# A change to a kernel

A Trainium2 kernel in raw Bass. Each change is traced through the code before it is run; then its result is given, and at the end why.

## The inputs

From the reference program:

~~~python
D_MODEL = 1024
BATCH = 1
SEQ = 512
DEPTH = 1
DA_HEADS = 8
DA_HEAD_DIM = 64
DA_V_DIM = 2 * DA_HEAD_DIM
DA_QK_WIDTH = DA_HEADS * 2 * DA_HEAD_DIM
DA_V_WIDTH = DA_HEADS * DA_V_DIM
DA_Q_BLOCK = 128
SSD_D_INNER = 2 * D_MODEL
SSD_HEAD_DIM = 64
SSD_HEADS = SSD_D_INNER // SSD_HEAD_DIM
SSD_GROUPS = 4
SSD_HEADS_PER_GROUP = SSD_HEADS // SSD_GROUPS
SSD_D_STATE = 128
SSD_BC_WIDTH = SSD_GROUPS * SSD_D_STATE
SSD_XBC_WIDTH = SSD_D_INNER + 2 * SSD_BC_WIDTH
SSD_CONV = 4
SSD_CHUNK = 256
DT_MIN = 0.001
DT_MAX = 0.1
N_BRANCHES = 2
IN_SPLITS = (DA_QK_WIDTH, DA_QK_WIDTH, DA_V_WIDTH, SSD_D_INNER, SSD_XBC_WIDTH, SSD_HEADS, N_BRANCHES * D_MODEL)
IN_WIDTH = sum(IN_SPLITS)
PEER_N_KEYS = 128
PEER_N_EXPERTS = PEER_N_KEYS * PEER_N_KEYS
PEER_HEADS = 8
PEER_TOPK = 16
PEER_QUERY_DIM = 256
PEER_HALF_DIM = PEER_QUERY_DIM // 2
PEER_TOKEN_BLOCK = 512
ALPHA = (2 * DEPTH) ** 0.25
BETA = (8 * DEPTH) ** -0.25
EPS = 1e-5
DEPTH_2 = 2
CHUNK = 64
N_MIXERS = 2
NEG = -1e30
def setup_inputs(seed=0):
    out = dict(first_inputs(seed))
    for name, value in second_inputs(seed + 1).items():
        if name != "x":
            out[name + "_2"] = value
    return out
def setup_inputs(seed=0):
    import zlib
    import numpy as np
    out = dict(_drawn_inputs(seed))
    spreads = {}
    factors = {'b_ada': 5.397,
     'conv_b': 8.0,
     'd_skip': 8.0,
     'ssd_norm_w': 6.539,
     'lambda_q1': 5.484,
     'lambda_k1': 8.0,
     'lambda_q2': 8.0,
     'lambda_k2': 8.0,
     'da_subln_w': 7.525,
     'rw_w2_2': 8.0,
     'rw_a0_2': 8.0,
     'rw_k_k_2': 8.0,
     'rw_k_a_2': 8.0,
     'rw_gn_w_2': 8.0,
     'rw_gn_b_2': 23.952,
     'ml_conv_b_2': 8.0,
     'ml_b_i_2': 64.0,
     'ml_hn_w_2': 8.0}
    for name, (base, spread) in spreads.items():
        noise = np.random.default_rng([zlib.crc32(name.encode()), seed]).standard_normal(out[name].shape)
        drawn = base * np.exp(spread * noise) if base else spread * noise
        out[name] = jnp.asarray(drawn.astype(out[name].dtype))
    for name, factor in factors.items():
        out[name] = (out[name] * factor).astype(out[name].dtype)
    return out
~~~

## The kernel

This version passes the check below. Parts that the changes do not touch are left out, as marked.

~~~python
from contextlib import ExitStack
import numpy as np
import concourse.bass as bass
from concourse import mybir
ALU = mybir.AluOpType
ACT = mybir.ActivationFunctionType
AX_X = mybir.AxisListType.X
F32 = mybir.dt.float32
F32R = mybir.dt.float32r
I32 = mybir.dt.int32
U32 = mybir.dt.uint32
P = 128
S = 512
D = 1024
KT = D // P
TB = S // P
# ... lines 17 to 41 left out
class Chain:
    def __init__(self, eng, sem):
        self.eng, self.sem, self.n = eng, sem, 0
    def restart(self):
        self.eng.sem_clear(self.sem)
        self.n = 0
    def __call__(self, ins):
        ins.then_inc(self.sem, 1)
        self.n += 1
        self.eng.wait_ge(self.sem, self.n)
class Phase:
# ... lines 53 to 57 left out
    def sb(self, name, shape, dt=F32):
        return self.ctx.enter_context(self.nc.sbuf_tensor(f"{self.name}_{name}", shape, dt))
    def ps(self, name, shape, dt=F32):
        return self.ctx.enter_context(self.nc.psum_tensor(f"{self.name}_{name}", shape, dt))
    def sem(self, name):
        s = self.ctx.enter_context(self.nc.semaphore(f"{self.name}_{name}"))
        self.sems.append(s)
        return s
# ... lines 66 to 74 left out
        last = nc.tensor.matmul(out, w[:, k], x[:, k], start=(k == 0), stop=(k == n - 1))
# ... lines 76 to 80 left out
        last = nc.tensor.matmul(out, w[1][:, k], x[0][:, k], start=False, stop=(k == n - 1))
    return last
def w_tile(dram, t, n=1):
    return dram[ds(t, n)].rearrange("a p k n -> (a p) k n")
def tile_at(buf, t):
    return buf[:, ds(t, 1)].rearrange("p a n -> p (a n)")
def setup_phase(nc, io, C):
    with Phase(nc, "setup") as ph:
        loaded, made, chain_s, v_s = ph.sem("loaded"), ph.sem("made"), ph.sem("chain"), ph.sem("vchain")
# ... lines 90 to 98 left out
        ps = ph.ps("ps", [P, 2])
        lsum = ph.sem("lsum")
        with ph.block() as block:
# ... lines 102 to 155 left out
            def _(pe):
                pe.wait_ge(made, 1)
                pe.wait_ge(lsum, 1)
                nc.tensor.matmul(ps[:], C.ones[:], lamp[:], start=True, stop=True).then_inc(lsum, 1)
            @block.scalar
            def _(act):
                act.wait_ge(lsum, 2)
                nc.scalar.activation(lame[:], ps[:], ACT.Exp).then_inc(act_s, 1)
                act.wait_ge(loaded, 32)
                nc.scalar.activation(C.csil[:, 0:16], C.v("c", 0, 16), ACT.Silu)
ADA_CHUNK, ADA_CHUNKS, ADA_FIRST = 512, 36, 4
def ada_sums(nc, link, part, w, csil, weighted):
    link(nc.vector.tensor_scalar(part, w[:, 0], csil[:, 0:1], None, ALU.mult))
    for k in range(1, KT):
# ... lines 170 to 173 left out
        else:
            ins.then_inc(weighted, 1)
HALF = ADA_CHUNK // 2
def ada_half(io, first, h):
    return io["w_ada"][first + h // 2][:, :, h % 2 * HALF:(h % 2 + 1) * HALF]
def ada_half_sums(nc, link, acc, part, w, csil, weighted):
    link(nc.vector.tensor_scalar(acc, w[:, 0], csil[:, 0:1], None, ALU.mult))
    for k in range(1, KT):
        ins = nc.vector.scalar_tensor_tensor(out=acc if k < KT - 1 else part, in0=w[:, k], scalar=csil[:, k:k + 1],
                                             in1=acc, op0=ALU.mult, op1=ALU.add)
        if k < KT - 1:
            link(ins)
        else:
            ins.then_inc(weighted, 1)
def ada_columns(nc, out, part, C):
# ... lines 189 to 194 stand in the diff
        weighted, summed, kept, chain_s = ph.sem("weighted"), ph.sem("summed"), ph.sem("kept"), ph.sem("chain")
        bias_s = ph.sem("biased")
        w = ph.sb("w", [P, ADA_FIRST, KT, ADA_CHUNK])
        part = ph.sb("part", [P, ADA_FIRST, ADA_CHUNK])
        acc = ph.ps("acc", [P, ADA_FIRST, 512])
        with ph.block() as block:
            @block.sync
            def _(sp):
                for c in range(ADA_FIRST):
                    sp.dma_start(w[:, c], w_tile(io["w_ada"], c)).then_inc(loaded[c], 16)
            @block.vector
            def _(dve):
                link = Chain(dve, chain_s)
                for c in range(ADA_FIRST):
                    dve.wait_ge(loaded[c], 16)
                    ada_sums(nc, link, part[:, c], w[:, c], C.csil[:, 0:8], weighted)
                dve.wait_ge(kept, ADA_FIRST)
                nc.vector.tensor_tensor(C.mod[:, 0:16], C.mod[:, 0:16], C.v("b_ada", 0, 16), ALU.add
                                        ).then_inc(bias_s, 1)
# ... lines 214 to 216 left out
            def _(pe):
                for c in range(ADA_FIRST):
                    pe.wait_ge(weighted, c + 1)
# ... lines 220 to 222 left out
                    last.then_inc(summed, 1)
            @block.scalar
            def _(act):
                for c in range(ADA_FIRST):
                    act.wait_ge(summed, c + 1)
                    nc.scalar.activation(C.mod[:, 4 * c:4 * c + 4], acc[:, c, 0:4], ACT.Copy).then_inc(kept, 1)
def norm_phase(nc, C, name, src, dst, groups, size, count, eps, weight=None, bias=None, center=False, mod=None,
               times=None):
    with Phase(nc, name) as ph:
        squared, summed, sqrt_in, rooted = (ph.sem(n) for n in ("squared", "summed", "sqrt_in", "rooted"))
        centered, averaged, chain_s = ph.sem("centered"), ph.sem("averaged"), ph.sem("chain")
        RING = 4
# ... lines 235 to 238 left out
        acc = ph.ps("acc", [P, 2, S])
        avg = ph.ps("avg", [P, S])
        tiles = groups * size
        with ph.block() as block:
# ... lines 243 to 270 left out
            def _(dve):
# ... lines 272 to 278 left out
                def spread(g):
                    dve.wait_ge(rooted, g + 1)
                    link(nc.vector.reciprocal(inv[:, g % 2], var[:, g % 2]))
                    for t in range(g * size, g * size + size):
# ... lines 283 to 292 left out
                        if mod is not None:
                            layer, part = mod
# ... lines 295 to 333 left out
def mixing_gates(i):
    counts = [1, 2, 1, 2, 1, 2, 1, 1, 5]
    first = sum(counts[:i])
# ... lines 337 to 393 left out
def branches_phase(nc, io, C):
# ... lines 395 to 400 left out
    with Phase(nc, "br") as ph:
        loaded = [ph.sem(f"loaded{r}") for r in range(2)]
# ... lines 403 to 412 left out
        chain_s = ph.sem("chain")
# ... lines 414 to 430 left out
        mx, nb, sums, rec = (ph.sb(n, [P, 8]) for n in ("mx", "nb", "sums", "rec"))
# ... lines 432 to 438 left out
        ea, at = flat[:, 0:20 * P], flat[:, 20 * P:30 * P]
# ... lines 440 to 453 left out
        with ph.block() as block:
# ... lines 455 to 678 left out
            def _(act):
# ... lines 680 to 734 left out
                def keep_turn(p, qb):
                    keep(f"t{qb}", p, at[:, qb * (qb + 1) // 2 * P:(qb + 1) * (qb + 2) // 2 * P],
                         part=slice(0, (qb + 1) * P))
# ... lines 738 to 833 left out
            def _(dve):
# ... lines 835 to 866 left out
                def conv(kind, n):
# ... lines 868 to 871 left out
                    col = n if kind == "x" else 16 + n + 4 * (kind == "C")
# ... lines 873 to 881 left out
                def weights(t):
                    g = t // 4
                    for h in range(2):
                        dve.wait_ge(exp_done, 2 * t + h + 1)
                        for sb in range(TB):
                            part = e[:, 2 * (t % 2) + h, cb_slice(sb)]
# ... lines 888 to 973 left out
def decay_weights(nc, dve, e, rows, col):
    for sb in range(TB):
        last = nc.vector.tensor_scalar(e[:, cb_slice(sb)], rows[:, sb * P:S], col(sb), 0.0, ALU.subtract, ALU.min)
# ... lines 977 to 990 stand in the diff
        return range(MIX_ADA * (t - 1) // LAST_ADA, MIX_ADA * t // LAST_ADA)
    def number(kind, i):
        return {"a": 0, "s": KT, "y": 2 * KT}[kind] + i
    with Phase(nc, "mix") as ph:
        loaded = [ph.sem(f"loaded{r}") for r in range(2)]
        stage_loaded = [ph.sem(f"stage_loaded{r}") for r in range(STAGE)]
        gate_loaded = [ph.sem(f"gate_loaded{r}") for r in range(2)]
        ada_loaded = [ph.sem(f"ada_loaded{r}") for r in range(RING)]
        (x_high, x_low, w_high, w_low, projected, kept, opened, mixed, m_high, m_low, weighted, summed, mod_ready,
         chain_s) = (ph.sem(n) for n in ("x_high", "x_low", "w_high", "w_low", "projected", "kept", "opened", "mixed",
                                         "m_high", "m_low", "weighted", "summed", "mod_ready", "chain"))
# ... lines 1002 to 1005 left out
        gate = ph.sb("gate", [P, 2, S])
        aw = ph.sb("aw", [P, RING, KT, HALF])
# ... lines 1008 to 1020 stand in the diff
                def load_source(b):
                    if b >= STAGE:
                        sp.wait_ge(x_low, b - STAGE + 1)
# ... lines 1024 to 1028 left out
                def load_ada(h):
                    if h >= RING:
                        sp.wait_ge(weighted, h - RING + 1)
                    sp.dma_start(aw[:, h % RING], ada_half(io, ADA_FIRST, h)).then_inc(ada_loaded[h % RING], 16)
                for t, (kind, i, half) in enumerate(W):
# ... lines 1034 to 1037 left out
                    sp.dma_start(wf[:, t % 2], src[:, KT * half:KT * half + KT]).then_inc(loaded[t % 2], 16)
# ... lines 1039 to 1050 left out
                    for h in halves_of(t - 1):
                        load_ada(h)
# ... lines 1053 to 1056 left out
                    nc.gpsimd.tensor_tensor(wl[:, t % SLOTS], wf[:, t % 2], wh[:, t % SLOTS], ALU.subtract
                                            ).then_inc(w_low, 1)
            @block.tensor
# ... lines 1060 to 1066 stand in the diff
                        pe.wait_ge(kept, r - BANKS + 1)
                    pe.wait_ge(w_low, t + 1)
                    first = {"a": 0, "s": KT + KT * half, "y": 0}[kind]
                    out, slot, parts = of(kind, i), t % SLOTS, 2 if kind == "s" else 1
                    for k in range(KT):
                        if i == 0 and kind != "y":
                            pe.wait_ge(x_low, first + k + 1)
                        if t == T - KT:
                            pe.wait_ge(m_low, k + 1)
                        at = first + k
                        nc.tensor.matmul(out, wh[:, slot, k], xh[:, at], start=(half == 0 and k == 0), stop=False)
                        nc.tensor.matmul(out, wh[:, slot, k], xl[:, at], start=False, stop=False)
                        last = nc.tensor.matmul(out, wl[:, slot, k], xh[:, at], start=False,
                                                stop=(half == parts - 1 and k == KT - 1))
                    last.then_inc(projected, 1)
# ... lines 1082 to 1084 left out
            def _(act):
                def w_highs(t):
                    if t >= T:
                        return
                    act.wait_ge(loaded[t % 2], 16 * (t // 2 + 1))
                    if t >= SLOTS:
                        act.wait_ge(projected, t - SLOTS + 1)
# ... lines 1092 to 1121 left out
            def _(dve):
                link = Chain(dve, chain_s)
                def source_low(b):
                    dve.wait_ge(x_high, b + 1)
                    nc.vector.tensor_tensor(xl[:, b], stage[:, b % STAGE], xh[:, b], ALU.subtract).then_inc(x_low, 1)
                def sums(h):
# ... lines 1128 to 1144 stand in the diff
                        return
                    r = number(kind, i)
                    dve.wait_ge(projected, t + 1)
# ... lines 1148 to 1150 left out
                    elif kind == "s":
# ... lines 1152 to 1154 left out
                        dve.sem_inc(kept, 1)
                        nc.vector.tensor_tensor(mix[:, i], mix[:, i], stage[:, i % STAGE], ALU.add).then_inc(mixed, 1)
                    else:
                        x = C.X[:, i]
                        link(nc.vector.tensor_scalar(stage[:, i % STAGE], of(kind, i), C.m(0, 2, i), None, ALU.mult))
                        dve.sem_inc(kept, 1)
# ... lines 1161 to 1167 left out
                for t in range(T + 1):
                    if t < SSD_TILES // 2:
                        source_low(KT + 2 * t)
                        source_low(KT + 2 * t + 1)
                    if t > KT and t % 2 == 1 and (t - 11) // 2 in range(KT - 1):
                        mixed_low((t - 11) // 2)
# ... lines 1174 to 1185 stand in the diff
        loaded = [ph.sem(f"loaded{r}") for r in range(SLOTS)]
        x_high, x_low, w_high, w_low, projected, kept, chain_s = (ph.sem(n) for n in (
            "x_high", "x_low", "w_high", "w_low", "projected", "kept", "chain"))
        if halves is None:
# ... lines 1190 to 1195 left out
        acc = ph.ps("acc", [P, SLOTS, S])
        COL = 48 * layer + 8 * part
        with ph.block() as block:
            @block.sync
            def _(sp):
                with sp.Fori(0, KT // SLOTS) as i:
                    for r in range(SLOTS):
                        sp.wait_ge(w_low, SLOTS * i + r + 1)
                        sp.dma_start(wf[:, r], w_tile(weights, SLOTS * i + r)).then_inc(loaded[r], 16)
            @block.gpsimd
            def _(pool):
                pool.sem_inc(w_low, SLOTS)
# ... lines 1208 to 1212 left out
            def _(act):
                def w_highs(i, r):
                    act.wait_ge(loaded[r], 16 * (i + 1))
                    act.wait_ge(projected, SLOTS * i + r + 1)
# ... lines 1217 to 1264 left out
HEADS_PEER, TOPK = 8, 16
# ... lines 1266 to 1278 left out
GROUP = 4
# ... lines 1280 to 1284 left out
def peer_phase(nc, io, C):
# ... lines 1286 to 1290 left out
    with Phase(nc, "peer") as ph:
        keys_loaded = ph.sem("keys_loaded")
        loaded = [ph.sem(f"loaded{r}") for r in range(2)]
# ... lines 1294 to 1296 left out
        gate_loaded = [ph.sem(f"gate_loaded{r}") for r in range(2)]
        names = ("x_high", "x_low", "w_high", "w_low", "projected", "evicted", "scored", "score_kept", "selected",
                 "exp_in", "exp_out", "turned", "sel_kept", "rows_ready", "crossed", "gates_kept", "weighted",
# ... lines 1300 to 1306 stand in the diff
        aout = ph.sb("aout", [P, 2, S])
        keys = ph.sb("keys", [P, 2, P])
        q = C.H[:, 0:2]
        s = C.H[:, 2:4].rearrange("p j (b n) -> p j b n", n=P)
        pairs = C.H[:, 4:6].rearrange("p j (b x y) -> p (j b) x y", x=TOPK, y=TOPK)
# ... lines 1312 to 1323 left out
        first, second = ph.sb("first", [P, 2 * GROUP, P]), ph.sb("second", [P, 2 * GROUP, P])
# ... lines 1325 to 1327 left out
               for r in range(2)]
        ain = words[:, 4096:4096 + A_RING * S].rearrange("p (r n) -> p r n", n=S)
# ... lines 1330 to 1335 stand in the diff
        turn_banks = [sc[:, 0], sc[:, 1], banks[:, 6].rearrange("p (b n) -> p b n", n=P)]
        with ph.block() as block:
            @block.sync
            def _(sp):
                sp.dma_start(keys[:], io["keys"]).then_inc(keys_loaded, 16)
                def load(t):
# ... lines 1342 to 1345 left out
                    else:
                        query, expert = peer_tile(t)
                        src = w_tile(io["w_query"], query) if expert is None else w_tile(io["u"], expert)
                    sp.dma_start(wf[:, t % 2], src).then_inc(loaded[t % 2], 16)
# ... lines 1350 to 1357 left out
                def load_weights(e):
                    if e % 4 == 0:
                        g = e // 4
                        if g >= 2:
                            sp.wait_ge(weighted, 4 * (g - 1))
                        sp.dma_start(gin[g % 2], io["gates"][:, :, 4 * g:4 * g + 4].rearrange("b p i t -> p b (i t)")
                                     ).then_inc(gate_loaded[g % 2], 16)
                    if e >= A_RING:
                        sp.wait_ge(weighted, e - A_RING + 1)
# ... lines 1367 to 1384 left out
                for e in range(P):
                    if e + A_RING - 1 < P:
# ... lines 1387 to 1392 stand in the diff
                    pool.wait_ge(w_high, t + 1)
                    nc.gpsimd.tensor_tensor(wl[:, t % SLOTS], wf[:, t % 2], wh[:, t % SLOTS], ALU.subtract
                                            ).then_inc(w_low, 1)
            @block.scalar
            def _(act):
                act.sem_inc(evicted, BANKS)
                act.sem_inc(score_kept, 1)
                act.sem_inc(gates_kept, 2)
                def w_highs(t):
                    act.wait_ge(loaded[t % 2], 16 * (t // 2 + 1))
                    if t >= SLOTS:
                        act.wait_ge(projected, t - SLOTS + 1)
                    nc.scalar.activation(wh[:, t % SLOTS], wf[:, t % 2], ACT.Copy).then_inc(w_high, 1)
                def evict(t):
                    query, e = peer_tile(t)
                    act.wait_ge(projected, t + 1)
                    if e is None:
                        if query < 2:
                            act.wait_ge(x_low, KT)
                        else:
                            act.wait_ge(scored, 2 * (query // 2))
                        nc.scalar.activation(q[:, query % 2], acc[:, t % BANKS], ACT.Copy).then_inc(evicted, 1)
                    else:
                        if e >= 2:
                            act.wait_ge(act_stored[e % 2], 16 * (e // 2))
                        nc.scalar.activation(aout[:, e % 2], acc[:, t % BANKS], ACT.Gelu).then_inc(evicted, 1)
# ... lines 1419 to 1464 left out
            def _(pe):
# ... lines 1466 to 1493 left out
                def add_values(e, slot, begin=False, end=False):
# ... lines 1495 to 1503 left out
                    last.then_inc(projected, 1)
# ... lines 1505 to 1522 left out
                with pe.Fori(0, (SCORE_TILES - GATE_AT - GATE_TILES) // SLOTS) as i:
# ... lines 1524 to 1529 left out
                with pe.Fori(1, P // SLOTS - 1) as i:
                    for m in range(SLOTS):
# ... lines 1532 to 1537 stand in the diff
                    dve.wait_ge(x_high, k + 1)
                    nc.vector.tensor_tensor(xl[:, k], C.H[:, k], xh[:, k], ALU.subtract).then_inc(x_low, 1)
                dve.sem_inc(crossed, 2)
                dve.wait_ge(x_low, KT)
                link = Chain(dve, chain_s)
                grid = [P, TB, TOPK, TOPK]
                with dve.Fori(0, HEADS_PEER) as i:
# ... lines 1545 to 1560 left out
                    at = ds(i * TOPK, TOPK)
# ... lines 1562 to 1586 left out
                def weights(e):
# ... lines 1588 to 1592 left out
                    nc.vector.tensor_tensor(wts[:, e % 2].rearrange(split, t=GATE_BLOCK),
                                            ain[:, e % A_RING].rearrange(split, t=GATE_BLOCK),
                                            gin[e // 4 % 2][:, :, e % 4], ALU.mult).then_inc(weighted, 1)
                weights(0)
                for e in range(P):
                    if e + 1 < P:
                        weights(e + 1)
# ... lines 1600 to 1613 stand in the diff
CHUNK = 64
CHUNKS = S // CHUNK
DECAY = -float(np.exp(-0.5))
SCRATCH = {"logits": (2 * KT, P, S), "cum": (SSD_HEADS, S), "branches": (KT + SSD_TILES, P, S), "stabilisers": (2, 8, S), "gates": (S // 32, P, P, 32),
           "acts": (P, P, S)}
def swiglu_phases(nc, io, C, layer):
    with ExitStack() as ctx:
        hid_h = ctx.enter_context(nc.sbuf_tensor(f"hid_h{layer}", [P, FF_TILES, S], F32R))
        hid_l = ctx.enter_context(nc.sbuf_tensor(f"hid_l{layer}", [P, FF_TILES, S], F32R))
        with Phase(nc, f"up{layer}") as ph:
            BANKS, SLOTS = 4, 2
            loaded = [ph.sem(f"loaded{r}") for r in range(SLOTS)]
            (x_high, x_low, w_high, w_low, projected, silu_done, made, kept, hid_high) = (ph.sem(n) for n in (
                "x_high", "x_low", "w_high", "w_low", "projected", "silu_done", "made", "kept", "hid_high"))
# ... lines 1628 to 1641 stand in the diff
                @block.gpsimd
                def _(pool):
                    pool.sem_inc(w_low, SLOTS)
                    with pool.Fori(0, ROUNDS) as i:
                        for b in range(BANKS):
                            pool.wait_ge(w_high, BANKS * i + b + 1)
                            nc.gpsimd.tensor_tensor(wl[:, b % SLOTS], wf[:, b % SLOTS], wh[:, b % SLOTS], ALU.subtract
                                                    ).then_inc(w_low, 1)
# ... lines 1650 to 1658 stand in the diff
                                if b == 0:
                                    pe.wait_ge(x_low, k + 1)
                                nc.tensor.matmul(acc[:, b], wh[:, s, k], xh[:, k], start=(k == 0), stop=False)
                                nc.tensor.matmul(acc[:, b], wh[:, s, k], xl[:, k], start=False, stop=False)
                                last = nc.tensor.matmul(acc[:, b], wl[:, s, k], xh[:, k], start=False,
                                                        stop=(k == KT - 1))
                            last.then_inc(projected, 1)
                @block.scalar
                def _(act):
                    act.sem_inc(silu_done, 2)
                    def w_highs(i, b):
                        s = b % SLOTS
                        act.wait_ge(loaded[s], 32 * i + 16 * (b // SLOTS + 1))
                        act.wait_ge(projected, BANKS * i + b + 1)
                        nc.scalar.activation(wh[:, s], wf[:, s], ACT.Copy).then_inc(w_high, 1)
                    def silu(i, n):
                        act.wait_ge(projected, BANKS * i + 2 * n + 1 + SLOTS)
                        act.wait_ge(made, 2 * i + n + 1)
                        nc.scalar.activation(act_sb[:, n], acc[:, 2 * n], ACT.Silu).then_inc(silu_done, 1)
# ... lines 1678 to 1691 left out
                    for b in range(SLOTS):
                        w_highs(0, b)
                        for k in range(4 * b, 4 * b + 4):
                            nc.scalar.activation(xh[:, k], C.H[:, k], ACT.Copy).then_inc(x_high, 1)
                    with act.Fori(0, ROUNDS - 1) as i:
                        turn(i, True)
                    turn(ROUNDS - 1, False)
                @block.vector
                def _(dve):
                    dve.sem_inc(made, 2)
                    dve.sem_inc(kept, 2)
# ... lines 1703 to 1709 stand in the diff
                            dve.wait_ge(kept, 2 * i + n + 1)
                            nc.vector.tensor_tensor(prod[:, n], act_sb[:, n], acc[:, 2 * n + 1], ALU.mult
                                                    ).then_inc(made, 1)
# ... lines 1713 to 1721 stand in the diff
        small_loaded, mixed, projected, kept, small_done, part_done, diff_s = (ph.sem(n) for n in (
            "small_loaded", "mixed", "projected", "kept", "small_done", "part_done", "diff"))
        w = ph.sb("w", [P, 2, KT, P])
# ... lines 1725 to 1736 stand in the diff
        with ph.block() as block:
# ... lines 1738 to 1756 stand in the diff
                    nc.vector.tensor_tensor(diff[:, k, 1:S], C.H[:, k, 0:S - 1], C.H[:, k, 1:S], ALU.subtract)
# ... lines 1758 to 1776 stand in the diff
                        last = nc.vector.scalar_tensor_tensor(out=xs[:, n % 2, k], in0=diff[:, k],
# ... lines 1778 to 1796 stand in the diff
                        for r in range(2):
                            pe.wait_ge(loaded[r], 16 * (i + 1))
                            pe.wait_ge(kept, 2 * i + r + 1)
# ... lines 1800 to 1807 stand in the diff
                    product(nc, sacc[0:cols[1] - cols[0], n], ws[:, :, cols[0]:cols[1]], xs[:, (n + 3) % 2], KT
                            ).then_inc(small_done, 1)
                    if n < 2:
# ... lines 1811 to 1817 stand in the diff
                with act.Fori(0, 12) as i:
                    for r in range(2):
                        act.wait_ge(projected, 2 * i + r + 3)
                        nc.scalar.activation(tile_at(rkv, 2 * i + r), acc[:, r], ACT.Copy).then_inc(kept, 1)
# ... lines 1822 to 1856 left out
def rwkv_heads_phase(nc, io, C, rkv, wl, al, gl, gl2):
# ... lines 1858 to 1860 left out
    with Phase(nc, "rw") as ph:
# ... lines 1862 to 1867 left out
        chain_s = ph.sem("chain")
# ... lines 1869 to 1901 left out
        with ph.block() as block:
# ... lines 1903 to 1907 left out
            def _(pe):
# ... lines 1909 to 1945 left out
                def spread(name, j, rows):
                    out = begin(name, j)
                    for b in range(TB):
                        at = slice(b * P, (b + 1) * P)
# ... lines 1950 to 1953 left out
                def chain(j, c):
# ... lines 1955 to 2193 left out
            def _(dve):
# ... lines 2195 to 2240 left out
                def next_state(j, c):
                    dve.wait_ge(chained, 6 * j + c)
                    at = slice(c * CHUNK, (c + 1) * CHUNK)
# ... lines 2244 to 2370 left out
def mlstm_phase(nc, io, C):
# ... lines 2372 to 2376 left out
    SCORE_AT = [(0, 0, S), (1, 0, 384), (2, 0, 256), (1, 384, P)]
    with Phase(nc, "ml") as ph:
        loaded = [ph.sem(f"loaded{r}") for r in range(2)]
# ... lines 2380 to 2386 left out
        chain_s = ph.sem("chain")
# ... lines 2388 to 2407 left out
        def source(kind, n):
            first = {"q": 0, "k": 4, "v": 8, "g": 16}
# ... lines 2410 to 2412 left out
        with ph.block() as block:
# ... lines 2414 to 2437 left out
            def _(pe):
# ... lines 2439 to 2470 left out
                def scores(h):
# ... lines 2472 to 2475 left out
                    for sb in (0, 1, 3, 2):
                        n, at, width = SCORE_AT[sb]
# ... lines 2478 to 2683 left out
            def _(dve):
# ... lines 2685 to 2703 left out
                def weights(h):
                    dve.wait_ge(exp_done, h + 1)
                    parts = [e[:, buf(h), cb_slice(sb)] for sb in range(TB)]
# ... lines 2707 to 2710 left out
                    def weigh(sb):
                        n, at, width = SCORE_AT[sb]
# ... lines 2713 to 2801 left out
        def sb(name, shape):
            return ctx.enter_context(nc.sbuf_tensor(name, shape, F32))
# ... lines 2804 to 2815 left out
class Consts:
    def __init__(self, nc, ctx):
        def sb(name, shape, dt=F32):
            return ctx.enter_context(nc.sbuf_tensor(name, shape, dt))
        self.X, self.H = sb("X", [P, KT, S]), sb("H", [P, KT, S])
        self.vec = sb("vec", [P, VEC_COLS])
        self.mod = sb("mod", [P, 144])
        self.csil = sb("csil", [P, 16])
        self.ones, self.ones_bd, self.ident = sb("ones", [P, P]), sb("ones_bd", [P, P]), sb("ident", [P, P])
# ... lines 2825 to 2829 left out
    def v(self, name, k=0, n=1):
        return self.vec[:, ds(VEC_AT[name] + k, n)]
    def m(self, layer, part, k):
        col = 48 * layer + 8 * part + k
# ... lines 2834 to 2836 left out
        C = Consts(nc, ctx)
# ... lines 2838 to 2849 left out
def columns(v):
    return np.asarray(v).reshape(-1, P).T
def layouts(i):
# ... lines 2853 to 2857 left out
        "w_ada": np.concatenate([tiles(w, 512) for w in (i["w_ada"][0], i["ada_w_2"][0], i["ada_w_2"][1])]),
# ... lines 2859 to 2872 left out
    parts = {
# ... lines 2874 to 2900 left out
        "w_rw": tiles(big),
# ... lines 2902 to 2917 left out
    io = {k: nc.dram_tensor(f"in_{k}", a.shape, mybir.dt.from_np(a.dtype), kind="ExternalInput").ap()
          for k, a in arrays.items()}
    io["out"] = nc.dram_tensor("out_x", (P, KT, S), F32, kind="ExternalOutput").ap()
    for name, shape in SCRATCH.items():
        io[name] = nc.dram_tensor(name, shape, F32).ap()
# ... lines 2923 to 2926 left out
~~~

## The check

Each version is built for the chip and then run in the instruction-level simulator with its race detector on. The run must end, and the outputs must be finite and agree with the reference within bounds. A version can fail by a data race, a semaphore race, a deadlock, NaN or inf, wrong values, a read of memory that it has not written, or a refusal by the build. The simulator fills memory that was never written with NaN and refuses most reads of bytes that still belong to an earlier tile. The race detector takes semaphore waits and drains, with what follows from them, as order. Queue order serves between TensorE's matmuls and transposes, except in the row-tile case below; on another engine it does not order a compute instruction's write after an earlier compute instruction's read, whatever the distance. It also counts as data races, when nothing orders them, two engines on one PSUM bank and 32-partition quadrant, reads included; two matmuls from different row tiles of one tiling mode into one bank and quadrant; and two Pool instructions in which different Q7 cores both read or both write the same 16 partitions, the cores being counted from each operand's start partition. A wait on an engine's compute instruction covers its earlier compute instructions. Most reads of SBUF or PSUM bytes last written under another tensor's name are refused, padding included.

## Change 1, to the kernel above

~~~diff
--- before.py
+++ after.py
@@ -189,6 +189,21 @@
     for n in range(HALF // P):
         last = nc.tensor.matmul(out[:, n:n + 1], part[:, n * P:(n + 1) * P], C.ones[:, 0:1], start=True, stop=True)
     return last
+PIECES = 24
+def ada_piece(io, layer, n):
+    c, h = divmod(n, 2)
+    return io["w_ada"][12 * layer + c][:, 4 * h:4 * h + 4]
+def ada_step(nc, acc, out, w, csil, k):
+    if k == 0:
+        return nc.vector.tensor_scalar(acc, w, csil[:, 0:1], None, ALU.mult)
+    return nc.vector.scalar_tensor_tensor(out=out if k == KT - 1 else acc, in0=w, scalar=csil[:, k:k + 1], in1=acc,
+                                          op0=ALU.mult, op1=ALU.add)
+def add_bias(nc, C, link, layer, sums):
+    at = 48 * layer
+    link(nc.vector.tensor_tensor(C.mod[:, at:at + 48], sums, C.v("b_ada", at, 48), ALU.add))
+    for part_n in (1, 4):
+        col = at + 8 * part_n
+        link(nc.vector.tensor_scalar(C.mod[:, col:col + 8], C.mod[:, col:col + 8], 1.0, None, ALU.add))
 def ada_phase(nc, io, C):
     with Phase(nc, "ada") as ph:
         loaded = [ph.sem(f"loaded{r}") for r in range(ADA_FIRST)]
@@ -977,14 +992,13 @@
     return last
 MIX_TILES = [("a", i, 0) for i in range(KT)] + [("s", i, h) for i in range(KT) for h in range(2)] + [
     ("y", i, 0) for i in range(KT)]
-MIX_ADA = 40
+MIX_ADA = 16
 def mix_phase(nc, io, C):
     W = MIX_TILES
     T = len(W)
     BANKS, SLOTS, STAGE, RING = 5, 2, 4, 3
     SOURCES = KT + SSD_TILES
-    LAST_ADA = 28
-    OF_LAYER0 = 16
+    LAST_ADA = 20
     def halves_of(t):
         if not 1 <= t <= LAST_ADA:
             return range(0)
@@ -1008,13 +1022,10 @@
         part = ph.sb("part", [P, 2, HALF])
         bank = ph.ps("bank", [P, BANKS, S])
         asum = ph.ps("asum", [P, 2, HALF])
-        mods = ph.ps("mods", [P, 2, 512])
+        mods = ph.ps("mods", [P, 2 * MIX_ADA])
         mix = C.H
         def of(kind, i):
             return bank[:, number(kind, i) % BANKS]
-        def columns_of(h):
-            layer = h >= OF_LAYER0
-            return mods[:, int(layer), 2 * (h - OF_LAYER0 * layer):2 * (h - OF_LAYER0 * layer) + 2]
         with ph.block() as block:
             @block.sync
             def _(sp):
@@ -1060,7 +1071,7 @@
             def _(pe):
                 def columns(h):
                     pe.wait_ge(weighted, h + 1)
-                    ada_columns(nc, columns_of(h), part[:, h % 2], C).then_inc(summed, 1)
+                    ada_columns(nc, mods[:, 2 * h:2 * h + 2], part[:, h % 2], C).then_inc(summed, 1)
                 for t, (kind, i, half) in enumerate(W):
                     r = number(kind, i)
                     if half == 0 and r >= BANKS:
@@ -1128,17 +1139,11 @@
                     dve.wait_ge(ada_loaded[h % RING], 16 * (h // RING + 1))
                     if h >= 2:
                         dve.wait_ge(summed, h - 1)
-                    csil = C.csil[:, 0:8] if h < OF_LAYER0 else C.csil[:, 8:16]
-                    ada_half_sums(nc, link, asum[:, h % 2], part[:, h % 2], aw[:, h % RING], csil, weighted)
-                def finish(layer):
-                    dve.wait_ge(summed, MIX_ADA if layer else OF_LAYER0)
-                    at, end = (48, 96) if layer else (16, 48)
-                    link(nc.vector.tensor_tensor(C.mod[:, at:end], mods[:, layer, 0:end - at], C.v("b_ada", at, end - at),
-                                                 ALU.add))
-                    for part_n in (1, 4):
-                        col = 48 * layer + 8 * part_n
-                        if layer or part_n == 4:
-                            link(nc.vector.tensor_scalar(C.mod[:, col:col + 8], C.mod[:, col:col + 8], 1.0, None, ALU.add))
+                    ada_half_sums(nc, link, asum[:, h % 2], part[:, h % 2], aw[:, h % RING], C.csil[:, 0:8], weighted)
+                def finish():
+                    dve.wait_ge(summed, MIX_ADA)
+                    link(nc.vector.tensor_tensor(C.mod[:, 16:48], mods[:], C.v("b_ada", 16, 32), ALU.add))
+                    link(nc.vector.tensor_scalar(C.mod[:, 32:40], C.mod[:, 32:40], 1.0, None, ALU.add))
                 def take(t):
                     kind, i, half = W[t]
                     if kind == "s" and half == 0:
@@ -1174,12 +1179,11 @@
                     if t == T - KT:
                         take(t - 1)
                         mixed_low(KT - 1)
-                        finish(0)
+                        finish()
                     for h in halves_of(t):
                         sums(h)
                     if t >= 1 and t != T - KT:
                         take(t - 1)
-                finish(1)
 def split_residual_phase(nc, C, name, weights, kt, layer, part, alpha, src=None, halves=None):
     SLOTS = 2
     with Phase(nc, name) as ph:
@@ -1300,7 +1304,10 @@
                  "wt_high", "wt_low")
         (x_high, x_low, w_high, w_low, projected, evicted, scored, score_kept, selected, exp_in, exp_out, turned,
          sel_kept, rows_ready, crossed, gates_kept, weighted, wt_high, wt_low) = (ph.sem(n) for n in names)
+        piece_loaded = [ph.sem(f"piece_loaded{r}") for r in range(2)]
+        stepped, columns_s, x_done = (ph.sem(n) for n in ("stepped", "columns", "x_done"))
         chain_s = ph.sem("chain")
+        parts = ph.sb("parts", [P, 8, ADA_CHUNK])
         xh, xl = ph.sb("xh", [P, KT, S], F32R), ph.sb("xl", [P, KT, S], F32R)
         wf = ph.sb("wf", [P, 2, KT, P])
         wh, wl = ph.sb("wh", [P, SLOTS, KT, P], F32R), ph.sb("wl", [P, SLOTS, KT, P], F32R)
@@ -1330,6 +1337,15 @@
         wts = words[:, 6144:6144 + 2 * S].rearrange("p (r n) -> p r n", n=S)
         twh, twl = ph.sb("twh", [P, 2, S], F32R), ph.sb("twl", [P, 2, S], F32R)
         banks = ph.ps("y", [P, KT, S])
+        tables = (first, second)
+        def part_of(c):
+            if c < 8:
+                return parts[:, c]
+            c, h = divmod(c - 8, 2)
+            return tables[c][:, 4 * h:4 * h + 4].rearrange("p a n -> p (a n)")
+        def step_at(e):
+            n = e - 8
+            return n if 0 <= n < 12 * KT else None
         acc = banks[:, 0:2]
         sc = banks[:, 2:4].rearrange("p j (b n) -> p j b n", n=P)
         cross = banks[:, 4:6].rearrange("p j (b n) -> p j b n", n=P)
@@ -1387,6 +1403,12 @@
                         load_weights(e + A_RING - 1)
                     if e + SLOTS < P:
                         load(SCORE_TILES + e + SLOTS)
+                    if e % 4 == 1 and (e - 5) // 4 in range(PIECES):
+                        n = (e - 5) // 4
+                        if n >= 2:
+                            sp.wait_ge(stepped, 4 * (n - 1))
+                        sp.dma_start(C.H[:, 4 * (n % 2):4 * (n % 2) + 4], ada_piece(io, 1, n)
+                                     ).then_inc(piece_loaded[n % 2], 16)
             @block.gpsimd
             def _(pool):
                 for t in range(TILES):
@@ -1532,6 +1554,13 @@
                         add_values(SLOTS * i + m, m)
                 for m in range(SLOTS):
                     add_values(P - SLOTS + m, m, end=(m == SLOTS - 1))
+                pe.wait_ge(stepped, 12 * KT)
+                pe.wait_ge(x_done, 1)
+                for c in range(12):
+                    for n in range(4):
+                        last = nc.tensor.matmul(banks[:, 0, 4 * c + n:4 * c + n + 1], part_of(c)[:, n * P:(n + 1) * P],
+                                                C.ones[:, 0:1], start=True, stop=True)
+                last.then_inc(columns_s, 1)
             @block.vector
             def _(dve):
                 for k in range(KT):
@@ -1600,14 +1629,26 @@
                     dve.wait_ge(wt_high, e + 1)
                     nc.vector.tensor_tensor(twl[:, e % 2], wts[:, e % 2], twh[:, e % 2], ALU.subtract
                                             ).then_inc(wt_low, 1)
+                    if step_at(e) is not None:
+                        c, k = divmod(step_at(e), KT)
+                        n = 2 * c + k // 4
+                        if k % 4 == 0:
+                            dve.wait_ge(piece_loaded[n % 2], 16 * (n // 2 + 1))
+                        if k:
+                            dve.wait_ge(stepped, KT * c + k)
+                        ada_step(nc, part_of(c), part_of(c), C.H[:, 4 * (n % 2) + k % 4], C.csil[:, 8:16], k
+                                 ).then_inc(stepped, 1)
                 dve.wait_ge(projected, TILES)
                 dve.wait_ge(wt_low, P)
                 link.restart()
                 for k in range(KT):
                     r = k % 2
                     link(nc.vector.tensor_scalar(wts[:, r], banks[:, k], C.m(0, 5, k), None, ALU.mult))
+                    dve.sem_inc(x_done, 1)
                     nc.vector.scalar_tensor_tensor(out=C.X[:, k], in0=C.X[:, k], scalar=ALPHA, in1=wts[:, r],
                                                    op0=ALU.mult, op1=ALU.add)
+                dve.wait_ge(columns_s, 1)
+                add_bias(nc, C, link, 1, banks[:, 0, 0:48])
     norm_phase(nc, C, "ln2", C.X, C.X, 1, KT, D, EPS_LN, weight=lambda t: C.v("ln2_g", t),
                bias=lambda t: C.v("ln2_b", t), center=True)
 FF_TILES = 22
@@ -1628,14 +1669,32 @@
             xh, xl = ph.sb("xh", [P, KT, S], F32R), ph.sb("xl", [P, KT, S], F32R)
             wf = ph.sb("wf", [P, SLOTS, KT, P])
             wh, wl = ph.sb("wh", [P, SLOTS, KT, P], F32R), ph.sb("wl", [P, SLOTS, KT, P], F32R)
+            piece_loaded = [ph.sem(f"piece_loaded{r}") for r in range(2)]
+            stepped, columns_s, chain_s = (ph.sem(n) for n in ("stepped", "columns", "chain"))
+            part = ph.sb("part", [P, 2, ADA_CHUNK])
+            asum, mods = ph.ps("asum", [P, 2, ADA_CHUNK]), ph.ps("mods", [P, 48])
             act_sb, prod = ph.sb("act", [P, 2, S]), ph.sb("prod", [P, 2, S])
             acc = ph.ps("acc", [P, BANKS, S])
             ROUNDS = FF_TILES // 2
+            def pieces(at):
+                n = PIECES * (at - 2) // 18
+                end = PIECES * (at - 1) // 18
+                return range(n, end) if layer == 0 and 2 <= at < 20 else range(0)
             with ph.block() as block:
                 @block.sync
                 def _(sp):
-                    with sp.Fori(0, ROUNDS) as i:
+                    def load_piece(n):
+                        if n == 0:
+                            sp.wait_ge(x_low, KT)
+                        if n >= 2:
+                            sp.wait_ge(stepped, 4 * (n - 1))
+                        sp.dma_start(C.H[:, 4 * (n % 2):4 * (n % 2) + 4], ada_piece(io, 2, n)
+                                     ).then_inc(piece_loaded[n % 2], 16)
+                    for i in range(ROUNDS):
                         for b in range(BANKS):
+                            if b % 2 == 0:
+                                for n in pieces(2 * i + b // 2 + 1):
+                                    load_piece(n)
                             sp.wait_ge(w_low, BANKS * i + b + 1)
                             sp.dma_start(wf[:, b % SLOTS], w_tile(io["w_gu"], i * BANKS + (2 * FF_TILES * layer + b))
                                          ).then_inc(loaded[b % SLOTS], 16)
@@ -1650,9 +1709,19 @@
                 @block.tensor
                 def _(pe):
                     pe.sem_inc(projected, SLOTS)
-                    with pe.Fori(0, ROUNDS) as i:
+                    def columns(c):
+                        pe.wait_ge(stepped, KT * (c + 1))
+                        for n in range(4):
+                            last = nc.tensor.matmul(mods[:, 4 * c + n:4 * c + n + 1], part[:, c % 2, n * P:(n + 1) * P],
+                                                    C.ones[:, 0:1], start=True, stop=True)
+                        last.then_inc(columns_s, 1)
+                    for i in range(ROUNDS):
                         for b in range(BANKS):
                             s = b % SLOTS
+                            if b % 2 == 0:
+                                for n in pieces(2 * i + b // 2 - 1):
+                                    if n % 2:
+                                        columns(n // 2)
                             pe.wait_ge(w_low, BANKS * i + b + 1 + SLOTS)
                             pe.wait_ge(silu_done if b % 2 == 0 else made, 2 * i + b // 2 + 1)
                             for k in range(KT):
@@ -1703,7 +1772,18 @@
                     for k in range(KT):
                         dve.wait_ge(x_high, k + 1)
                         nc.vector.tensor_tensor(xl[:, k], C.H[:, k], xh[:, k], ALU.subtract).then_inc(x_low, 1)
-                    with dve.Fori(0, ROUNDS) as i:
+                    link = Chain(dve, chain_s)
+                    def steps(n):
+                        c, h = divmod(n, 2)
+                        dve.wait_ge(piece_loaded[h], 16 * (c + 1))
+                        if h == 0 and c >= 2:
+                            dve.wait_ge(columns_s, c - 1)
+                        for k in range(4 * h, 4 * h + 4):
+                            if k:
+                                dve.wait_ge(stepped, KT * c + k)
+                            ada_step(nc, asum[:, c % 2], part[:, c % 2], C.H[:, k], C.csil[:, 8:16], k
+                                     ).then_inc(stepped, 1)
+                    for i in range(ROUNDS):
                         for n in range(2):
                             dve.wait_ge(projected, BANKS * i + 2 * n + 2 + SLOTS)
                             dve.wait_ge(silu_done, 2 * i + n + 3)
@@ -1713,9 +1793,13 @@
                             dve.wait_ge(hid_high, 2 * i + n + 1)
                             nc.vector.tensor_tensor(tile_at(hid_l, 2 * i + n), prod[:, n], tile_at(hid_h, 2 * i + n),
                                                     ALU.subtract).then_inc(kept, 1)
+                            for m in pieces(2 * i + n):
+                                steps(m)
+                    if layer == 0:
+                        dve.wait_ge(columns_s, 12)
+                        add_bias(nc, C, link, 2, mods[:])
         split_residual_phase(nc, C, f"down{layer}", io["w_down"][KT * layer:KT * layer + KT], FF_TILES, 1 + layer, 5, 1.0,
                              halves=(hid_h, hid_l))
-LATER = 24
 def rwkv_project_phase(nc, io, C, rkv, wl, al, gl, gl2):
     with Phase(nc, "rwproj") as ph:
         loaded = [ph.sem(f"loaded{r}") for r in range(2)]
@@ -1725,12 +1809,6 @@
         ws = ph.sb("ws", [P, KT, 288])
         diff = ph.sb("diff", [P, KT, S])
         xs = ph.sb("xs", [P, 2, KT, S])
-        ada_loaded = [ph.sem(f"ada_loaded{r}") for r in range(2)]
-        weighted, summed, mod_s, chain_s = (ph.sem(n) for n in ("weighted", "summed", "mod", "chain"))
-        aw = ph.sb("aw", [P, 2, KT, HALF])
-        part = ph.sb("part", [P, LATER // 2, HALF])
-        asum = ph.ps("asum", [P, 2, HALF])
-        mods = ph.ps("mods", [P, 2 * LATER])
         acc = ph.ps("acc", [P, 2, S])
         sacc = ph.ps("sacc", [P, 4, S])
         parts = (0, 2, 3, 1, 4, 5)
@@ -1738,19 +1816,10 @@
             @block.sync
             def _(sp):
                 sp.dma_start(ws[:], io["w_rw_small"]).then_inc(small_loaded, 16)
-                def load_ada(h):
-                    if h >= 2:
-                        sp.wait_ge(weighted, h - 1)
-                    sp.dma_start(aw[:, h % 2], ada_half(io, 24, h)).then_inc(ada_loaded[h % 2], 16)
-                for t in range(24):
-                    sp.wait_ge(projected, t + 1)
-                    sp.dma_start(w[:, t % 2], w_tile(io["w_rw"], t)).then_inc(loaded[t % 2], 16)
-                    if t < 14:
-                        load_ada(t)
-                    if t >= 16:
-                        load_ada(t - 2)
-                for h in range(22, LATER):
-                    load_ada(h)
+                with sp.Fori(0, 12) as i:
+                    for r in range(2):
+                        sp.wait_ge(projected, 2 * i + r + 1)
+                        sp.dma_start(w[:, r], w_tile(io["w_rw"], 2 * i + r)).then_inc(loaded[r], 16)
             @block.vector
             def _(dve):
                 for k in range(KT):
@@ -1758,19 +1827,7 @@
                     nc.vector.tensor_scalar(diff[:, k, 0:1], C.H[:, k, 0:1], -1.0, None, ALU.mult
                                             ).then_inc(diff_s, 1)
                 dve.wait_ge(diff_s, KT)
-                link = Chain(dve, chain_s)
-                def sums(first):
-                    for h in range(first, first + LATER // 2):
-                        if h >= LATER // 2:
-                            dve.wait_ge(summed, h - LATER // 2 + 1)
-                        dve.wait_ge(ada_loaded[h % 2], 16 * (h // 2 + 1))
-                        ada_half_sums(nc, link, asum[:, h % 2], part[:, h % (LATER // 2)], aw[:, h % 2],
-                                      C.csil[:, 8:16], weighted)
                 for n, which in enumerate(parts):
-                    if n == 2:
-                        sums(0)
-                    if n == 3:
-                        sums(LATER // 2)
                     if n >= 2:
                         dve.wait_ge(part_done, n - 1)
                     for k in range(KT):
@@ -1778,19 +1835,9 @@
                                                               scalar=C.v("mix", 8 * which + k), in1=C.H[:, k],
                                                               op0=ALU.mult, op1=ALU.add)
                     last.then_inc(mixed, 1)
-                dve.wait_ge(summed, LATER)
-                nc.vector.tensor_tensor(C.mod[:, 96:144], mods[:], C.v("b_ada", 96, 48), ALU.add).then_inc(mod_s, 1)
-                dve.wait_ge(mod_s, 1)
-                for part_n in (1, 4):
-                    col = 96 + 8 * part_n
-                    nc.vector.tensor_scalar(C.mod[:, col:col + 8], C.mod[:, col:col + 8], 1.0, None, ALU.add)
             @block.tensor
             def _(pe):
                 pe.sem_inc(projected, 2)
-                def columns(first):
-                    for h in range(first, first + LATER // 2):
-                        pe.wait_ge(weighted, h + 1)
-                        ada_columns(nc, mods[:, 2 * h:2 * h + 2], part[:, h % (LATER // 2)], C).then_inc(summed, 1)
                 for n in range(3):
                     pe.wait_ge(mixed, n + 1)
                     with pe.Fori(4 * n, 4 * n + 4) as i:
@@ -1800,8 +1847,6 @@
                             product(nc, acc[:, r], w[:, r], xs[:, n % 2], KT).then_inc(projected, 1)
                     pe.wait_ge(projected, 2 + 8 * (n + 1))
                     pe.sem_inc(part_done, 1)
-                    if n == 1:
-                        columns(0)
                 pe.wait_ge(small_loaded, 16)
                 for n, cols in enumerate(((0, 64), (64, 128), (128, 256))):
                     pe.wait_ge(mixed, n + 4)
@@ -1811,7 +1856,6 @@
                         pe.wait_ge(small_done, n + 1)
                         pe.sem_inc(part_done, 1)
                 product(nc, sacc[0:32, 3], ws[:, :, 256:288], xs[:, 1], KT).then_inc(small_done, 1)
-                columns(LATER // 2)
             @block.scalar
             def _(act):
                 act.sem_inc(kept, 2)
~~~

### Trace

**1. Hunks in order.**
- `ada_piece`, `ada_step`, `add_bias` are new. A piece is half of a 512-column chunk, `[P, 4, 512]`.
- Mix: `MIX_ADA` goes 40 to 16 and `LAST_ADA` 28 to 20; `mods` shrinks to `[P, 32]`; there is a single `finish()`.
- Peer: adds `parts` (16 KiB per partition), `piece_loaded`, `stepped`, `columns_s`, `x_done`. Pieces land in `C.H`, sums go to `parts`, `first`, `second`, and columns go to bank 0.
- Up: adds `part`, `asum`, `mods` and the same semaphores. Sync, PE and DVE loops become unrolled Python loops with piece work inserted, active for `layer == 0` only.
- Rwproj: the old layer-2 work and its waits are removed, and sync returns to a `Fori`.

**2. Mix.** Are all layer-0 columns summed? Chunks 0–3 belong to the ada phase, and 16 halves cover chunks 4–11, hence `C.mod[:, 16:48]`. `mods[:, 2 * h:2 * h + 2]` for h=15 ends at column 32, matching `C.v("b_ada", 16, 32)`. The +1 on columns 32–39 is part 4. `halves_of(20)` ends at 16, and `finish()` comes at t=24 after `mixed_low(KT - 1)`, so PE is not held by it through `m_low`. The PE call of `columns` is in left-out lines. The rate per tile falls from at most 2 to at most 1, so the waits get looser.

**3. Peer, pieces in `C.H`.** Could a piece overwrite live `q`, `s` or `pairs`? Sync issues piece n at e = 5 + 4n. At e=5, `load_weights(8)` has just waited `weighted >= 8 - A_RING + 1`. The `words` offsets 4096 and 6144 give A_RING = 4, hence 5. `weighted` is posted by DVE in the expert loop after the selection, and a wait covers the earlier DVE instructions. The DVE reads of `s` and `pairs` are therefore ordered. The storing of gates lies in left-out lines.

Reuse: n=2 goes at e=13 and waits `stepped >= 4`. DVE does steps 0–3 at e=8–11. A middle case, n=12, goes at e=53 and waits 44; step 43 is at e=51. The last, n=23, goes at e=97 and waits 88; step 87 is at e=95. Does DVE at e=95 need anything sync issues at e=97 or later? `weights(96)` needs acts 96, issued at sync e=93. This closes.

DVE consumption: step 0 is at e=8 with `piece_loaded[0] >= 16`. Piece 22 needs 16·12 = 192, and the even pieces number 12. The chain `dve.wait_ge(stepped, KT * c + k)` orders each in-place step after the previous one. When k=0 the sum goes to a new slot through `tensor_scalar`, so nothing unwritten is read.

**4. Peer, tail.** PE waits `stepped >= 96` and `x_done >= 1`. DVE increments `x_done` after `link(...)` for k=0, which has waited for the read of `banks[:, 0]`. PE then writes bank 0 while DVE reads banks 1–7: different banks. The column matmuls each stand alone with `start=True`; by the Trainium skill's PSUM page `first_mm` clears bits, not data, so earlier columns survive. `add_bias` waits `columns_s`, and both of its later adds are linked. Columns 48–95 belong to layer 1, and `csil[:, 8:16]` is the later layers' vector. No fault here.

**5. Up, operands and space.** PSUM: `asum` 2 banks, `mods` 1, `acc` 4, so 7 of 8. Does `[P, 48]` ahead of `acc` push it off a bank edge? The removed rwproj code placed a `[P, 48]` tensor before `acc [P, 2, S]` in a passing build, so that placement is accepted. In `ada_step` the only PSUM input is `in1=acc`; `in0` and the scalar are SBUF, so the one-PSUM-input limit holds. SBUF grows by 4 KiB, and the whole total cannot be formed from the printed lines.

**6. Up, first overwrite of `C.H`.** `if n == 0: sp.wait_ge(x_low, KT)` comes before piece 0. All `xl` reads are then complete, and DVE had waited `x_high` for each ACT read. This is safe.

**7. Up, `pieces` by hand.** From `PIECES * (at - 2) // 18` to `PIECES * (at - 1) // 18`:
- at=2: 0 to 1, {0}.
- at=3: 24//18 = 1 to 48//18 = 2, {1}.
- at=4: 2 to 72//18 = 4, {2, 3}.
- at=5: {4}. at=19: {22, 23}.

All 24 are covered once.

**8. Up, sync against DVE.** Sync takes `pieces(2 * i + b // 2 + 1)` before loading tile 4i+b, b even, so it is one position ahead. DVE runs `steps(m)` for `pieces(2 * i + n)` after the product of (i, n). Can the wait inside `load_piece` depend on a tile sync has yet to load?

Sync, first trips:
- i=0, b=0: pieces(1), empty; loads tiles 0, 1.
- i=0, b=2: pieces(2) = {0}; loads tiles 2, 3.
- i=1, b=0: pieces(3) = {1}; loads tiles 4, 5.
- i=1, b=2: pieces(4) = {2, 3}, both before tile 6.

Piece 2 waits `stepped >= 4`, which is `steps(0)`. DVE does this at i=1, n=0 after `projected >= 4 + 0 + 2 + 2 = 8`. PE primes `projected` with 2, so six tiles, 0–5, suffice, and those are loaded. Piece 2 goes out.

Piece 3 waits `stepped >= 4 * (3 - 1) = 8`, which needs `steps(1)`. Piece 1 is in pieces(3), so DVE runs it at i=1, n=1, after `dve.wait_ge(projected, BANKS * i + 2 * n + 2 + SLOTS)` = 4 + 2 + 2 + 2 = 10. Less the prime, that is eight products, tiles 0–7.

**9. Is tile 6 obtainable some other way?** PE for i=1, b=2 waits `w_low >= 4 + 2 + 1 + 2 = 9`. Pool primes 2, so seven split tiles are needed, including tile 6. Pool waits `w_high`, and ACT's `w_highs` waits `loaded[s] >= 32 * i + 16 * (b // SLOTS + 1)`; for tile 6 that is 32 + 32 = 64 on `loaded[0]`, the fourth load of slot 0. Slot 0 has had tiles 0, 2 and 4, giving 48. The only issuer of tile 6 is the sync line after `load_piece(3)`.

The cycle: sync waits for `stepped` 8; DVE waits for `projected` 10; PE waits for `w_low` 9; Pool waits for ACT; ACT waits for tile 6 from sync. `stepped` stands at 4 for ever. No timing alters it, since every count is fixed.

**10. Other places.** PE `columns(0)` runs at position 4 for pieces(3), later than `steps(1)` needs, and does not bear on the cycle. Rwproj: the removed waits on `weighted` and `summed` go with their removed increments, and the restored `Fori` loads 24 tiles with `projected >= 2i+r+1` as before. `LATER` has no remaining printed use.

**11. Weighing.** Mix and peer trace clean on the printed lines. The cycle in `up0` is certain on every schedule: the two-piece group {2, 3} is requested one position early, while its second piece needs the buffer that DVE frees only after a product that needs the next tiles. The forecast is a hang in the first SwiGLU up phase, with sync stuck at `sp.wait_ge(stepped, 4 * (n - 1))` for n=3.

Verdict before the run: it deadlocks (chance of passing: 3 in 100).

### Result

The version deadlocked.

~~~text
DeadlockException: Deadlock detected!
simulate(): machine quiescent with 6 timeline(s) still parked — deadlock:
  Core 0: ACT waits for SP, SP waits for DVE, DVE waits for ACT.
  The program has branches, so an instruction said to be still to come may never run.
  Core 0: ACT is stuck at I-29127 (FusedRegOps, just before kernel.py:1742): up0_loaded0 (Sem134) is 48 and must be >= 64. SP I-22253 (DMACopy, kernel.py:1699) would add 16, but comes 2 instructions after I-22249, where SP is stuck; 18 more instructions would add to it.
  Core 0: SP is stuck at I-22249 (DMACopy, kernel.py:1691): up0_stepped (Sem121) is 0 and must be >= 4. DVE I-23838 (TensorScalarPtr, kernel.py:198) would add 1, but comes 3 instructions after I-23833, where DVE is stuck; 95 more instructions would add to it.
  Core 0: DVE is stuck at I-23833 (EventSemaphore, just before kernel.py:1791): up0_silu_done (Sem127) is 4 and must be >= 5. ACT I-23730 (Activation, kernel.py:1746) adds 1 on each pass of its loop, and ACT is stuck in that loop at I-29127; 3 more instructions would add to it.
  Core 0: PL is stuck at I-22389 (TensorTensor, kernel.py:1707): up0_w_high (Sem130) is 6 and must be >= 7. ACT I-23723 (Activation, kernel.py:1742) adds 1 on each pass of its loop, and ACT is stuck in that loop at I-29127; 5 more instructions would add to it.
  Core 0: PE is stuck at I-22572 (EventSemaphore, just before kernel.py:1730): up0_w_low (Sem129) is 8 and must be >= 9. PL I-22381 (TensorTensor, kernel.py:1707) adds 1 on each pass of its loop, and PL is stuck in that loop at I-22389; 3 more instructions would add to it.
~~~

## Trying a fix

Step 9's cycle through tile 6 closes one piece earlier. SP stands in `load_piece(2)`: `up0_stepped` is 0 and must be 4, for piece 0. DVE runs `steps(0)` after position 2, but waits there for `silu_done` 5 at 4, the edge that step 8 omits. ACT is parked before that Silu: `up0_loaded0` is 48, and tile 6 needs 64. SP issues tile 6 only after pieces 2 and 3, because the added `pieces(2 * i + b // 2 + 1)` asks one position early. The Silu of position p comes behind the weights of position p+1, so a request that waits for steps at p may stand no earlier than position p+2. Delaying the request mends every group; parting only {2, 3} would not release piece 2.

~~~diff
--- before.py
+++ after.py
@@ -1694,5 +1694,5 @@
                         for b in range(BANKS):
                             if b % 2 == 0:
-                                for n in pieces(2 * i + b // 2 + 1):
+                                for n in pieces(2 * i + b // 2 - 1):
                                     load_piece(n)
                             sp.wait_ge(w_low, BANKS * i + b + 1)
~~~

Pieces used at position p are now requested at p+1. Piece n-2 is used at p-1 or earlier, and its Silu needs tiles only through position p, already loaded. The last pair goes out at position 20 of 0 to 21, and PE's columns add no cycle. The main risk is ACT's left-out order: `hid_high` likely precedes the next pair of weights at even positions too. A race or wrong values after `up0` could also have been hidden. Chance of passing: 82 in 100.

The patched version passed the check.

The passing run confirms that the later request ends the deadlock, and the check found no second fault behind it; the patched version was not run on a chip. The patch cures the cycle and gives up some prefetch: pieces 0 and 1, which wait for no steps, also go out two positions later. "asks one position early" fits piece 2; piece 3, by the try's own p+2 rule, was two early. That rule takes ACT's order from left-out lines; the message shows it for tile 6 only.

## Why change 1 failed

A queue stopped on a wait issues nothing behind it. A wait that guards a buffer's reuse may therefore stand in the queue only where its consumer can finish without anything that this queue issues behind the wait. The rule comes from the code.

Before the change the sync queue of the up phase waited only on `w_low`, which no DVE step on a later load could hold back. The change put waits on `stepped` into the same queue, ahead of weight tiles.

That ACT splits tile 6 before the third Silu lies in left-out lines; the message shows it.

The Trainium skill's page on hangs lists unsatisfiable semaphore waits as a cause, so a chip would hang too (not run).

The trace in hindsight. Step 8's look-ahead, with step 9's count for tile 6, decided it; the loop was met one piece earlier than traced.

Step 8 is false: "so six tiles, 0–5, suffice" and "Piece 2 goes out". The printed `silu_done` wait also had to pass, and piece 2 never left.

Step 9 is false: "sync waits for `stepped` 8" (4); "DVE waits for `projected` 10" (`silu_done` 5); "`stepped` stands at 4" (0).

Step 11 is false: "for n=3"; it is n=2.

Step 1's "the same semaphores" is inexact, without bearing on the result: the up phase adds `chain_s` and has no `x_done`.

The counts 48, 64 and `w_low` 9 hold. Piece 3's cycle is real by the printed lines, though never reached; the patched version lacks it. Mix and peer, partly left out, did not stop the failing run, and they stand unchanged in the patched version.

To carry over. When buffer-reuse loads are put on a queue that also feeds the main pipeline, list for each reuse wait every semaphore its consumer waits on, ACT's included, and check that none needs a load queued behind that wait.
